# A change to a kernel

A Trainium2 kernel in Tile. Each change is traced through the code before it is run; then its result is given, and at the end why.

## The inputs

From the reference program:

~~~python
D_MODEL = 1024
BATCH = 1
SEQ = 512
DEPTH = 2
CTX_LEN = 256
GRID_W = 64
N_HEADS = 8
QK_NOPE = 64
QK_ROPE = 32
V_DIM = 64
Q_LORA = 256
KV_LORA = 256
ROPE_THETA = 10000.0
Q_BLOCK = 128
ATTN_SCALE = 1.0 / math.sqrt(QK_NOPE + QK_ROPE)
CONV_WIDTH = 512
CONV_K = 3
S5_WIDTH = 512
S5_GROUP = 16
S5_GROUPS = S5_WIDTH // S5_GROUP
S5_STATE = 64
DT_MIN = 1e-3
DT_MAX = 1e-1
N_BRANCH = 3
D_FF = 4 * D_MODEL
EPS = 1e-6
OFF_Q = 0
OFF_KV = OFF_Q + Q_LORA
OFF_PE = OFF_KV + KV_LORA
OFF_CB = OFF_PE + QK_ROPE
OFF_CC = OFF_CB + CONV_WIDTH
OFF_CX = OFF_CC + CONV_WIDTH
OFF_S5 = OFF_CX + CONV_WIDTH
OFF_G = OFF_S5 + S5_WIDTH
IN_COLS = OFF_G + N_BRANCH * D_MODEL
kernel_name = 'hybrid_mla_shortconv_s5_dit_block'
~~~

The reference program's inputs, by name, type and shape:

~~~text
x: float32 [1, 512, 1024]
c: float32 [1, 1024]
ctx: float32 [1, 256, 1024]
c_ctx: float32 [1024]
ada_w: float32 [2, 1024, 6144]
ada_b: float32 [2, 6144]
norm_mix: float32 [2, 1024]
w_in: float32 [2, 1024, 5664]
mla_q_norm: float32 [2, 256]
mla_w_uq: float32 [2, 256, 768]
mla_kv_norm: float32 [2, 256]
mla_w_ukv: float32 [2, 256, 1024]
mla_w_o: float32 [2, 512, 1024]
conv_w: float32 [2, 3, 512]
conv_w_out: float32 [2, 512, 1024]
s5_a_re: float32 [2, 2, 32, 64]
s5_a_im: float32 [2, 2, 32, 64]
s5_log_dt: float32 [2, 2, 32]
s5_b_re: float32 [2, 2, 32, 64, 16]
s5_b_im: float32 [2, 2, 32, 64, 16]
s5_c_re: float32 [2, 2, 32, 16, 64]
s5_c_im: float32 [2, 2, 32, 16, 64]
s5_d: float32 [2, 512]
s5_w_glu: float32 [2, 512, 2048]
w_out: float32 [2, 1024, 1024]
norm_mlp: float32 [2, 1024]
mlp_w1: float32 [2, 1024, 4096]
mlp_w2: float32 [2, 4096, 1024]
norm_final: float32 [1024]
~~~

## The kernel

This version passes the check below. Parts that the changes do not touch are left out, as marked.

~~~python
import math
from contextlib import ExitStack
import numpy as np
import concourse.bass as bass
import concourse.tile as tile
from concourse import mybir
from concourse._compat import with_exitstack
F32 = mybir.dt.float32
F32R = mybir.dt.float32r
I32 = mybir.dt.int32
AF = mybir.ActivationFunctionType
OP = mybir.AluOpType
AX = mybir.AxisListType
PSUM = bass.MemoryType.PSUM
DRAM = bass.MemoryType.DRAM
D = 1024
KD = D // 128
NL = 512
NCX = 256
NTOK = NL + NCX
HEADS = 8
G = 32
CH = 16
T = 8
NCHUNK = NTOK // T
NCC = NCX // T
DFF = 4096
EPS = 1e-6
O_Q, O_KV, O_PE, O_CB, O_CC, O_CX, O_S5, O_G = 0, 256, 512, 544, 1056, 1568, 2080, 2592
SCALE = 1.0 / math.sqrt(96.0)
MAGIC = 12582912.0
V_MIX, V_MLP, V_CONV, V_Q, V_KV, V_C = 0, 16, 32, 56, 60, 64
NVEC = 80
NSLAB = 39
NWR, NWH = 5, 4
# ... lines 36 to 48 stand in the diff
                  s5_log_dt, s5_b_re, s5_b_im, s5_c_re, s5_c_im, s5_d, s5_w_glu, w_out, norm_mlp, mlp_w1,
                  mlp_w2, norm_final, rope, out, dbg=None):
    nc = tc.nc
    mark = dbg or (lambda *a: None)
    cst = ctx.enter_context(tc.tile_pool(name="cst", bufs=1))
    big = ctx.enter_context(tc.tile_pool(name="big", bufs=1))
    wpool = ctx.enter_context(tc.tile_pool(name="wts", bufs=2))
    slabs = ctx.enter_context(tc.tile_pool(name="slabs", bufs=NSLAB))
    sm = ctx.enter_context(tc.tile_pool(name="sm", bufs=2))
    psum = ctx.enter_context(tc.tile_pool(name="psum", bufs=2, space=PSUM))
    dram = ctx.enter_context(tc.tile_pool(name="dram", bufs=1, space=DRAM))
    def slab(name, dt=F32):
        return slabs.tile([128, NTOK], dt, name=name, tag="slab")
    def psA(name="psA"):
        return psum.tile([128, 1024], F32, name=name, tag="psA", bufs=2)
    def psB(name="psB"):
        return psum.tile([128, 512], F32, name=name, tag="psB", bufs=4)
    def psN(n):
        return psA() if n > 512 else psB()
    def f32(ap):
        return ap.bitcast(F32)
    ident = cst.tile([128, 128], F32, name="ident")
    nc.gpsimd.memset(ident, 0.0)
    nc.gpsimd.affine_select(ident[:], ident[:], compare_op=OP.not_equal, fill=1.0, base=0,
# ... lines 73 to 76 left out
    for o, src, n in ((V_MIX, norm_mix, 16), (V_MLP, norm_mlp, 16), (V_CONV, conv_w, 24), (V_Q, mla_q_norm, 4),
                      (V_KV, mla_kv_norm, 4), (V_C, c, 8), (V_C + 8, c_ctx, 8)):
        s = src if len(src.shape) == 1 else src.rearrange(
            {2: "a b -> (a b)", 3: "a b c -> (a b c)"}[len(src.shape)])
        nc.sync.dma_start(rows[o:o + n, 0:128], s.rearrange("(n p) -> n p", p=128))
    nc.sync.dma_start(rows[0:96, 128:256], ada_b.rearrange("l (n p) -> (l n) p", p=128))
    ptv = psB()
    nc.tensor.transpose(ptv[:, 0:NVEC], rows[0:NVEC, 0:128], ident[0:NVEC, 0:NVEC])
    nc.tensor.transpose(ptv[:, 128:224], rows[0:96, 128:256], ident[0:96, 0:96])
# ... lines 86 to 89 left out
    cz = cst.tile([128, KD, 32], F32, name="cz")
    nc.vector.memset(cz, 0.0)
    sgc = sm.tile([128, 16], F32, name="sgc")
    nc.scalar.activation(sgc, vec[:, V_C:V_C + 16], AF.Sigmoid)
    nc.vector.tensor_mul(cz[:, :, 0:2].rearrange("p k s -> p s k"),
                         vec[:, V_C:V_C + 16].rearrange("p (s k) -> p s k", s=2),
                         sgc.rearrange("p (s k) -> p s k", s=2))
    asp = [dram.tile([4, 128, NTOK], F32, name=f"asp{l}") for l in range(2)]
    xsp = dram.tile([KD, 128, NTOK], F32, name="xsp")
    vsp = [dram.tile([4, 128, NTOK], F32, name=f"vsp{l}") for l in range(2)]
    zsc = [dram.tile([G, 128, NCHUNK], F32, name=f"zsc{l}") for l in range(2)]
    ysc = [dram.tile([G, 128, NCHUNK], F32, name=f"ysc{l}") for l in range(2)]
# ... lines 102 to 109 stand in the diff
        return wpool.tile([128, 1024], F32R, name="wl", tag="wl", bufs=NWH)
    class Weights:
        def __init__(self, n, loads):
            self.n, self.loads = n, loads
        def load(self):
            self.raw = wraw()
            self.loads(self.raw)
        def split(self):
            self.hi, self.lo = whi(), wlo()
            nc.scalar.activation(self.hi[:, :self.n], self.raw[:, :self.n], AF.Copy)
            look.get("lo", nc.vector).tensor_sub(self.lo[:, :self.n], self.raw[:, :self.n], f32(self.hi[:, :self.n]))
        def cols(self, o, stride, nk):
            return [[w[:, o + k * stride:o + k * stride + 128] for k in range(nk)] for w in (self.hi, self.lo)]
    def block(src):
        nk, ncol = src.shape[0] // 128, src.shape[1]
        return Weights(nk * ncol, lambda raw: nc.sync.dma_start(
            raw[:, :nk * ncol].rearrange("p (k c) -> p k c", k=nk), src.rearrange("(k p) c -> p k c", p=128)))
    steps = []
    look = {"load": 4, "split": 2, "cap": 4}
    def step(fn, w=None, hold=False):
        steps.append((fn, w, hold))
    def emit():
        ws = [w for _, w, _ in steps if w is not None]
        done = {"load": 0, "split": 0, "live": 0}
        c = -1
        def ahead():
            while done["load"] < min(len(ws), c + 1 + look["load"]):
                ws[done["load"]].load()
                done["load"] += 1
            while done["split"] < len(ws) and (done["split"] <= c or (
                    done["split"] <= c + look["split"] and done["live"] < look["cap"])):
                if done["split"] == done["load"]:
                    break
                ws[done["split"]].split()
                done["split"] += 1
# ... lines 145 to 157 left out
    class Background:
# ... lines 159 to 162 left out
        def step(self, n=1):
            while n > 0 and self.q:
                try:
                    next(self.q[0])
# ... lines 167 to 172 left out
    def staged(items, *stages):
        st = [dict() for _ in items]
        for t in range(len(items) + len(stages) - 1):
            for s in reversed(range(len(stages))):
                if 0 <= t - s < len(items):
                    stages[s](items[t - s], st[t - s])
            yield
    def segs(nt):
        return ((0, NL),) if nt == NL else ((0, NL), (NL, NTOK))
    def mm_hi(ps, w, ah, sg, o=0):
# ... lines 183 to 187 left out
    def mm_lo(ps, w, al, sg, o=0):
# ... lines 189 to 191 left out
                nc.tensor.matmul(ps[:, s - o:e - o], w[0][k], al[k][:, s:e], start=False, stop=(k == n - 1))
    def mm3(ps, w, ah, al, sg, o=0):
        mm_hi(ps, w, ah, sg, o)
        mm_lo(ps, w, al, sg, o)
    def split(src, hi, lo):
        nc.scalar.activation(hi, src, AF.Copy)
        nc.vector.tensor_sub(lo, src, f32(hi))
    modT = [cst.tile([128, 48, 2], F32, name=f"mod{l}") for l in range(2)]
# ... lines 200 to 216 stand in the diff
    def ada_out(i, st):
        l, n, _ = i
        pt = psB()
        for b in range(2):
            nc.tensor.transpose(pt[:, b * 128:(b + 1) * 128], st["ev"][:, b * 128:(b + 1) * 128], ident)
        dst = modT[l][:, 2 * n:2 * n + 2, :]
        nc.vector.reduce_sum(dst, pt[:, 0:256].rearrange("p (b j r) -> p b r j", b=2, j=4)[:, :, 0:2, :], axis=AX.X)
        nc.vector.tensor_add(dst, dst, adab[:, l, 2 * n:2 * n + 2, None].to_broadcast([128, 2, 2]))
        if n // 4 in (1, 4):
            w, k = n // 16, 2 * (n % 4)
# ... lines 227 to 234 stand in the diff
        nc.vector.tensor_scalar(v, ss, scale, EPS, op0=OP.mult, op1=OP.add)
        nc.vector.tensor_scalar(y.bitcast(I32), v.bitcast(I32), -0.5, 1597463007.0, op0=OP.mult, op1=OP.add)
        for _ in range(3):
            nc.vector.tensor_mul(t, y, y)
            nc.vector.scalar_tensor_tensor(t, t, -0.5, v, op0=OP.mult, op1=OP.mult)
            nc.vector.scalar_tensor_tensor(y, t, 1.5, y, op0=OP.add, op1=OP.mult)
        return y
    def col_stats(acc, s, e, scale):
        ps = psB()
# ... lines 244 to 247 left out
        return rsqrt_(ps[:, 0:2 * n].rearrange("p (j t) -> p j t", t=2)[:, :, 0], n, scale)
    def bcast(r, n):
        ps = psN(n * 128)
        for j in range(n):
            nc.tensor.transpose(ps[:, j * 128:(j + 1) * 128], r[:, j:j + 1].to_broadcast([128, 128]), ident)
        return ps
    def modulate(l, w, X, rb, segments, xh, xl, ks=range(KD), lag=MLAG):
        sh = modT[l][:, 24 * w:24 * w + 8, :]
        ts = {}
        def hi(k):
            t = ts[k] = slab("t")
            for s, e, i in segments:
                nc.vector.scalar_tensor_tensor(t[:, s:e], X[:, k, s:e], amod[l][:, w, k, i:i + 1], rb(s, e),
                                               op0=OP.mult, op1=OP.mult)
                nc.scalar.activation(xh[k][:, s:e], t[:, s:e], AF.Identity, bias=sh[:, k, i:i + 1])
                if k % 2:
                    nc.scalar.activation(t[:, s:e], t[:, s:e], AF.Identity, bias=sh[:, k, i:i + 1])
        def lo(k):
            t = ts.pop(k)
            for s, e, i in segments:
                if k % 2:
                    nc.gpsimd.tensor_sub(xl[k][:, s:e], t[:, s:e], f32(xh[k][:, s:e]))
                else:
                    nc.vector.scalar_tensor_tensor(xl[k][:, s:e], t[:, s:e], sh[:, k, i:i + 1],
                                                   f32(xh[k][:, s:e]), op0=OP.add, op1=OP.subtract)
        ks = list(ks)
        for i in range(len(ks) + lag):
            if i < len(ks):
                hi(ks[i])
            if i >= lag:
                lo(ks[i - lag])
    def sq_acc(acc, src, s, e, first):
        if first:
            nc.scalar.activation(acc[:, s:e], src, AF.Square)
        else:
            q = slab("sq")
            nc.scalar.activation(q[:, s:e], src, AF.Square)
            nc.vector.tensor_add(acc[:, s:e], acc[:, s:e], q[:, s:e])
    arec = [cst.tile([128, 2, 2, G], F32, name=f"arec{l}") for l in range(2)]
# ... lines 287 to 292 stand in the diff
                              src[l].rearrange("d g p -> g d p"))
        nc.sync.dma_start(rw[64:96, 0:16], s5_d[l].rearrange("(g c) -> g c", c=CH))
        pt = psB()
        nc.tensor.transpose(pt[:, 0:64], rw[0:64, 0:128], ident[0:64, 0:64])
        nc.tensor.transpose(pt[0:16, 128:160], rw[64:96, 0:16], ident[64:96, 64:96])
        wk, pw = slab("s5wk"), slab("s5pw")
        nt_ = [0]
        def tl(n=1):
            o = nt_[0]
            nt_[0] += n * G
            assert nt_[0] <= NTOK
            return wk[:, o:o + n * G]
        ar, ai, dT, dt, mag, sn, cs, den, s_, c_, m_, u_ = (tl() for _ in range(12))
        ta, tb = tl(4), tl(4)
        z, n, r, q = (ta[:, i * G:i * G + G] for i in range(4))
        z2, n2, r2, q2 = (tb[:, i * G:i * G + G] for i in range(4))
        P = pw[:, 0:576].rearrange("p (k m g) -> p k m g", k=9, m=2)
        fr, fi, dTk = (pw[:, 576 + G * i:576 + G * i + G] for i in range(3))
        ve.tensor_copy(ar, pt[:, 0:32])
        ve.tensor_copy(ai, pt[:, 32:64])
        ve.tensor_copy(dTk[0:16], pt[0:16, 128:160])
        for dd in range(2):
            nc.sync.dma_start(dt[64 * dd:64 * dd + 64], s5_log_dt[l, dd].partition_broadcast(64))
        def weave(*chains):
            chains = list(chains)
            while chains:
                for c_ in list(chains):
                    if next(c_, c_) is c_:
                        chains.remove(c_)
        def exp_(o, src, z, n, r, q):
            yield ve.tensor_scalar(z, src, -87.0, 88.0, op0=OP.max, op1=OP.min)
# ... lines 324 to 327 left out
            yield ve.tensor_scalar(q, r, 1.0 / 5040, None, op0=OP.mult)
            for f in (720, 120, 24, 6, 2, 1):
                yield ve.scalar_tensor_tensor(q, q, 1.0 / f, r, op0=OP.add, op1=OP.mult)
            yield ve.tensor_scalar(n.bitcast(I32), n, 127.0, 8388608.0, op0=OP.add, op1=OP.mult)
            yield ve.scalar_tensor_tensor(o, q, 1.0, n, op0=OP.add, op1=OP.mult)
        def den_():
            yield ve.tensor_mul(den, ar, ar)
# ... lines 335 to 340 stand in the diff
        def mag_():
            yield ve.tensor_mul(mag, dt, ar)
            yield from exp_(mag, mag, z2, n2, r2, q2)
        def angle():
            yield ve.tensor_mul(z, dt, ai)
            yield ve.tensor_scalar(n, z, 2.0 / math.pi, MAGIC, op0=OP.mult, op1=OP.add)
            yield ve.tensor_scalar(n, n, MAGIC, None, op0=OP.subtract)
# ... lines 348 to 391 left out
        def cmul(*a, **k):
            for _ in cmul_(*a, **k):
                pass
        ve.tensor_mul(P[:, 1, 0], mag, cs)
        ve.tensor_mul(P[:, 1, 1], mag, sn)
        gp.memset(P[:, 0, 0], 1.0)
        gp.memset(P[:, 0, 1], 0.0)
        def powers():
            for i, k in ((1, 1), (2, 2), (4, 4)):
                v = lambda t: t[:, 0:k * G].rearrange("p (k g) -> p k g", k=k)
                a = [P[:, i, m, None, :].to_broadcast([128, k, G]) for m in range(2)]
                yield from cmul_(P[:, i + 1:i + 1 + k, 0], P[:, i + 1:i + 1 + k, 1], *a, P[:, 1:1 + k, 0],
                                 P[:, 1:1 + k, 1], s=(v(ta), v(tb)))
        def factor():
            ni = P[:, 1, 1]
            yield ve.tensor_scalar(m_, P[:, 1, 0], -1.0, None, op0=OP.add)
            yield ve.tensor_mul(mag, ni, ar)
            yield ve.tensor_mul(c_, ni, ai)
            yield ve.tensor_mul(s_, m_, ar)
            yield ve.tensor_mul(u_, m_, ai)
            yield ve.tensor_add(s_, s_, c_)
            yield ve.tensor_sub(mag, mag, u_)
            yield ve.tensor_mul(fr, s_, den)
            yield ve.tensor_mul(fi, mag, den)
        weave(powers(), factor())
        A = arec[l]
        for m in range(2):
            gp.tensor_copy(A[:, 0, m], P[:, 8, 0])
# ... lines 420 to 512 stand in the diff
    SEG1 = ((0, 256), (256, NL))
    E = {}
    def new_xn():
        E["xh"], E["xl"] = [slab("xh", F32R) for _ in range(KD)], [slab("xl", F32R) for _ in range(KD)]
# ... lines 517 to 522 stand in the diff
        xt = wraw()
        src = x[0, j * 128:(j + 1) * 128] if j < 4 else ctx_in[0, (j - 4) * 128:(j - 3) * 128]
        nc.sync.dma_start(xt, src)
        pt = psA()
        for k in range(KD):
            nc.tensor.transpose(pt[:, k * 128:(k + 1) * 128], xt[:, k * 128:(k + 1) * 128], ident)
        if j % 3 == 2:
            nc.vector.tensor_copy(X[:, :, j * 128:(j + 1) * 128], pt.rearrange("p (k t) -> p k t", k=KD))
        else:
# ... lines 532 to 543 stand in the diff
            for p, (wp, ap) in enumerate(((0, 0), (1, 0), (0, 1))):
# ... lines 545 to 566 stand in the diff
    bg.add(prep0)
    def rot_cols(v, o):
        s = v[:, :, o:o + 32].rearrange("p k (a b f) -> p k a b f", a=2, b=2)
        d = v[:, :, o + 32:o + 64].rearrange("p k (a b f) -> p k a b f", a=2, b=2)
        for a in range(2):
            nc.gpsimd.tensor_scalar(d[:, :, a, 0], s[:, :, a, 1], -1.0, None, op0=OP.mult)
            nc.gpsimd.tensor_copy(d[:, :, a, 1], s[:, :, a, 0])
    def roped(d, t):
        nc.gpsimd.tensor_mul(t[64:96, 0:NL], d[96:128, 0:NL], ropt[96:128, :])
        nc.gpsimd.tensor_mul(d[64:96, 0:NL], d[64:96, 0:NL], ropt[64:96, :])
        nc.gpsimd.tensor_add(d[64:96, 0:NL], d[64:96, 0:NL], t[64:96, 0:NL])
    def first_blocks(blocks, SEG, xargs, done):
        l, w, acc = xargs
        ps = {}
        def hi(i):
            def f(wt):
                ps[i] = psA()
                mm_hi(ps[i], wt.cols(0, 128, KD), E["xh"], SEG[:1])
            return f
        def mid():
            E["rc"] = col_stats(E[acc], *SEG[1], 1.0 / D)
# ... lines 588 to 590 left out
        def rest(release):
            s, e = SEG[1]
            rb = bcast(E["rc"], (e - s) // 128)
            modulate(l, w, E["X"], lambda a, b: rb[:, 0:b - a], [(s, e, 1 if s >= NL else 0)], E["xh"], E["xl"])
            for i in range(2):
                mm_lo(ps[i], blocks[i].cols(0, 128, KD), E["xl"], SEG[:1])
            for i in range(2):
                mm3(ps[i], blocks[i].cols(0, 128, KD), E["xh"], E["xl"], SEG[1:])
# ... lines 599 to 601 left out
    def layer(l):
        nt = NTOK if l == 0 else NL
        sg = segs(nt)
        sgA = segs(NTOK)
        SEG = SEG0 if l == 0 else SEG1
        nq = nt // 128
        win = lambda o: block(w_in[l, :, o:o + 128])
# ... lines 609 to 611 left out
        def win_mm(w, sgm):
            ps = psN(sgm[-1][1])
            mm3(ps, w.cols(0, 128, KD), E["xh"], E["xl"], sgm)
# ... lines 615 to 627 left out
        def lat_norm(nm, vcol, ntm):
            rb = bcast(L[nm][3], ntm // 128)
            hs, ls = [], []
            for t in range(2):
# ... lines 632 to 636 left out
                split(z[:, :ntm], h[:, :ntm], lo[:, :ntm])
# ... lines 638 to 643 left out
        def spill_x():
            for k in range(KD):
                nc.sync.dma_start(xsp[k], E["X"][:, k])
            if l == 0:
                bg.step(PR[1])
        if l == 0:
            step(lambda: [lat_in("kv", i, NTOK)(kvp[i]) for i in range(2)])
        else:
            first_blocks([win(O_KV), win(O_KV + 128)], SEG0, (l, 0, "acc"),
                         [lat_in("kv", 0, NTOK), lat_in("kv", 1, NTOK)])
        step(spill_x)
        bgq = (lambda: bg.step(PR[1])) if l == 0 else (lambda: None)
        step(lat_step("q", 0, nt, sg), win(O_Q))
        step(lambda: (lat_stats("kv", NTOK), bgq()))
        step(lat_step("q", 1, nt, sg), win(O_Q + 128))
        step(lambda: (lat_norm("kv", V_KV, NTOK), bgq()))
        def pe_load(raw):
            rv = raw.rearrange("p (k c) -> p k c", k=KD)
            nc.gpsimd.memset(rv[:, :, 0:64], 0.0)
            nc.sync.dma_start(rv[:, :, 64:96], w_in[l, :, O_PE:O_PE + 32].rearrange("(k p) c -> p k c", p=128))
            rot_cols(rv, 64)
        def pe_mm(w):
            ps = win_mm(w, sgA)
            KQ = L["KQ"] = big.tile([128, KD, NTOK], F32R, name="KQ", tag="X")
            L["pe"], rt = slab("pe"), slab("rt")
            nc.scalar.activation(L["pe"][64:128], ps[64:128, 0:NTOK], AF.Copy)
            roped(L["pe"], rt)
            L["KT"] = [KQ[:, i] for i in range(4)] + [slab("kt", F32R) for _ in range(4)]
        def pe_split():
            KT, pe = L["KT"], L["pe"]
            for i in range(4):
                nc.scalar.activation(KT[2 * i][64:96, :], pe[64:96], AF.Copy)
# ... lines 676 to 678 left out
        def s5_in(t):
            def f(w):
                ps = win_mm(w, sgA)
                z = slab("z")
                zv = z.rearrange("p (i c) -> p i c", i=T)
                nc.scalar.activation(zv[:, ::-1, NCC:], ps[:, 0:NL].rearrange("p (c i) -> p i c", i=T), AF.Copy)
                nc.vector.tensor_copy(zv[:, ::-1, 0:NCC], ps[:, NL:NTOK].rearrange("p (c i) -> p i c", i=T))
                for g in range(8):
                    nc.sync.dma_start(zsc[l][t * 8 + g].rearrange("(i h) c -> h i c", i=T), zv[16 * g:16 * g + 16])
            return f
        s5w = [win(O_S5 + t * 128) for t in range(4)]
        step(s5_in(0), s5w[0])
        step(lambda: (lat_norm("q", V_Q, nt), pe_split(), bgq(), look.update(load=1, split=1)))
        step(s5_in(1), s5w[1])
        def conv_c(w):
            ps = win_mm(w, sg)
            L["zc"] = slab("zc")
            nc.scalar.activation(L["zc"][:, :nt], ps[:, :nt], AF.Copy)
# ... lines 697 to 721 left out
        conv_blocks[3:3] = [(s5_in(2), s5w[2])]
        conv_blocks[7:7] = [(s5_in(3), s5w[3])]
# ... lines 724 to 727 left out
        def values_load(h):
            def f(raw):
                rv = raw[:, 0:512].rearrange("p (k h c) -> p k h c", k=2, h=4)
                for k in range(2):
                    nc.sync.dma_start(rv[:, k], wkv[:, k, h:h + 4, 64:128])
            return Weights(512, f)
        def values(h):
            def f(w):
# ... lines 736 to 739 left out
                for tp in range(3):
                    ps = psB()
                    for t2 in range(2):
                        tt = 2 * tp + t2
                        for k in range(2):
                            for i, (a, w_) in enumerate(((kvh, vh), (kvl, vh), (kvh, vl))):
# ... lines 746 to 749 left out
                    for i in range(4):
                        o = vt[h + i].rearrange("p (t m c) -> p t m c", t=6, m=2)[:, 2 * tp:2 * tp + 2]
                        nc.scalar.activation(o[:, :, 0], pv[:, :, i], AF.Copy)
                        nc.vector.tensor_sub(o[:, :, 1], pv[:, :, i], f32(o[:, :, 0]))
            return f
        def keys_load(h):
            def f(raw):
                rv = raw[:, 0:256].rearrange("p (k h c) -> p k h c", k=2, h=2)
# ... lines 758 to 770 left out
        def queries_load(h):
            def f(raw):
                rv = raw[:, 0:256].rearrange("p (k c) -> p k c", k=2)
# ... lines 774 to 786 left out
        units = [(0, range(6)), (1, range(6))] + ([(2, range(4, 6))] if l == 0 else [])
        def scores(h, half, kts):
            k0, k1 = kts[0] * 128, kts[-1] * 128 + 128
# ... lines 790 to 799 left out
                st = sm.tile([128, 2], F32, name="st", bufs=4)
# ... lines 801 to 807 left out
        def turned(kts, P):
            out_ = []
            for kp in range(0, len(kts), 2):
                pt = psB()
# ... lines 812 to 876 left out
        if l == 0:
            step(lambda: (bg.drain(), bg.add(ada(0, range(8, 24)))))
# ... lines 879 to 909 left out
        def drive_mm(q, st):
            if q == 0:
                E["W"] = big.tile([128, 2, G, NCHUNK], F32, name="W", tag="X")
            W = E["W"]
            for m in range(2):
# ... lines 915 to 919 left out
                wv = W[:, m, 4 * q:4 * q + 4]
# ... lines 921 to 933 left out
        def recur():
# ... lines 935 to 937 left out
            W = E["W"]
# ... lines 939 to 979 left out
        def branch(b, wsrc, after, late=None):
# ... lines 981 to 1001 left out
        def read_load(q, st):
# ... lines 1003 to 1009 left out
            W = E["W"]
            st["so"] = slab("so")
            sv = st["so"].rearrange("p (m g c) -> p m g c", m=2, g=4)
            wv = W[:, :, 4 * q:4 * q + 4]
# ... lines 1014 to 1069 left out
        def s5_ready():
            bg.drain()
            L["b"] = ([], [])
            for t in range(4):
                a, b = slab("gh", F32R), slab("gl", F32R)
                split(L["ge"][t][:, :nt], a[:, :nt], b[:, :nt])
                L["b"][0].append(a)
                L["b"][1].append(b)
        def glu_w(ft):
            def f(raw):
                rv = raw.rearrange("p (z k c) -> p z k c", z=2, k=4)
                for z in range(2):
                    nc.sync.dma_start(rv[:, z], s5_w_glu[l, :, z * D + ft * 128:z * D + ft * 128 + 128].rearrange(
# ... lines 1083 to 1098 left out
        def merged(fts):
            M = L.setdefault("mhl", ([], []))
            for ft in fts:
                a, b = slab("mh", F32R), slab("ml", F32R)
                split(m[ft][:, :nt], a[:, :nt], b[:, :nt])
                M[0].append(a)
                M[1].append(b)
        def load_x():
            E["X"] = new_x()
            for k in range(KD):
                nc.sync.dma_start(E["X"][:, k, :nt], xsp[k][:, :nt])
# ... lines 1110 to 1113 left out
        for ft in range(KD):
            step(glu(ft), glu_w(ft))
            if ft + GA[l] < KD:
# ... lines 1117 to 1119 left out
            if ft == KD - 2:
                step(lambda: merged(range(KD - 2)))
            elif ft == KD - 1:
                step(lambda: merged(range(KD - 2, KD)))
        tag('wout')
        def residual(ft, ps, w, s, e):
            i = 1 if s >= NL else 0
            X = E["X"]
            nc.vector.scalar_tensor_tensor(X[:, ft, s:e], ps, modT[l][:, 8 * w + ft, i:i + 1], X[:, ft, s:e],
                                           op0=OP.mult, op1=OP.add)
        def wout(ft):
            def f(w):
                ps = psN(nt)
                mm3(ps, w.cols(0, 128, KD), *L["mhl"], sg)
                if ft == 0:
                    E["acc"] = slab("acc")
                for s, e in sg:
                    residual(ft, ps[:, s:e], 2, s, e)
                sq_acc(E["acc"], E["X"][:, ft, :nt], 0, nt, ft == 0)
            return f
        def last_blocks(blocks, cols, acts, w, with_acc, nxt):
            def part(i, si, wt):
                s, e = SEG[si]
                for ft, o, stride, nk in cols[i]:
                    ps = psB()
                    mm3(ps, wt.cols(o, stride, nk), *acts(), SEG[si:si + 1], o=s)
                    residual(ft, ps[:, 0:e - s], w, s, e)
                    if with_acc:
                        sq_acc(E["acc"], E["X"][:, ft, s:e], s, e, ft == 0)
# ... lines 1149 to 1154 left out
        def norm_steps(ln, w):
            def a():
                E["r0"] = col_stats(E["acc"], *SEG[0], 1.0 / D)
            def b():
                s, e = SEG[0]
                rb = bcast(E["r0"], (e - s) // 128)
                new_xn()
                modulate(ln, w, E["X"], lambda a, b: rb[:, 0:b - a], [(s, e, 0)], E["xh"], E["xl"])
            return [a, b, None, None]
        for ft in range(4):
            step(wout(ft), block(w_out[l, :, ft * 128:(ft + 1) * 128]))
        last_blocks([block(w_out[l, :, ft * 128:(ft + 1) * 128]) for ft in range(4, KD)],
                    [[(ft, 0, 128, KD)] for ft in range(4, KD)], lambda: L["mhl"], 2, True, norm_steps(l, 1))
        tag('mlp')
        NF = 4
        NCK = DFF // (128 * NF)
        w1 = lambda c: block(mlp_w1[l, :, c * 128:(c + 1) * 128])
        H = {}
        def relu2(c):
            def f(ps):
# ... lines 1175 to 1178 left out
                split(r[:, :nt], a[:, :nt], b[:, :nt])
# ... lines 1180 to 1201 left out
        w2 = lambda cc, fp: block(mlp_w2[l, cc * NF * 128:(cc + 1) * NF * 128, fp * 256:(fp + 1) * 256])
        first_blocks([w1(0), w1(1)], SEG, (l, 1, "acc"), [relu2(0), relu2(1)])
        if l == 0:
            step(lambda: (bg.add(s5_prep(1)), bg2.add(ada(1, range(24)))))
        for c in range(2, NF):
            step(up(c), w1(c))
        for cc in range(NCK):
            if cc + 1 < NCK:
                step(up((cc + 1) * NF), w1((cc + 1) * NF))
                for fp in range(KD // 2):
                    step(down(cc, fp), w2(cc, fp))
                for c in range(1, NF):
                    step(up((cc + 1) * NF + c), w1((cc + 1) * NF + c))
        tag('tail')
        step(lambda: (bg.drain(), bg2.drain()))
        cols = [[(2 * fp + i, i * 128, 256, NF) for i in range(2)] for fp in range(KD // 2)]
        last = [w2(NCK - 1, fp) for fp in range(KD // 2)]
        if l == 0:
            step(lambda: E.update(acc=slab("acc")))
            last_blocks(last, cols, acts(NCK - 1), 5, True, norm_steps(1, 0))
        else:
            def final(j, part):
                def f():
                    if part == 0:
                        if j == 0:
                            E["nf"] = wraw()
                            nc.sync.dma_start(E["nf"], norm_final.partition_broadcast(128))
                        pt = E["pt", j] = psA()
                        for k in range(KD):
                            nc.tensor.transpose(pt[:, k * 128:(k + 1) * 128], E["X"][:, k, j * 128:(j + 1) * 128],
                                                ident)
                        junk = slab("junk")
                        ss = sm.tile([128, 2], F32, name="ssf")
                        nc.scalar.activation(junk[:, 0:512], pt[:, 0:512], AF.Square, accum_out=ss[:, 0:1])
                        nc.scalar.activation(junk[:, 0:512], pt[:, 512:1024], AF.Square, accum_out=ss[:, 1:2])
                        nc.vector.tensor_add(ss[:, 0:1], ss[:, 0:1], ss[:, 1:2])
                        r = rsqrt_(ss[:, 0:1], 1, 1.0 / D)
                        o = wraw()
                        nc.vector.scalar_tensor_tensor(o, pt, r, E["nf"], op0=OP.mult, op1=OP.mult)
# ... lines 1241 to 1248 left out
_INS = ["x", "c", "ctx", "c_ctx", "ada_w", "ada_b", "norm_mix", "w_in", "mla_q_norm", "mla_w_uq", "mla_kv_norm",
        "mla_w_ukv", "mla_w_o", "conv_w", "conv_w_out", "s5_a_re", "s5_a_im", "s5_log_dt", "s5_b_re", "s5_b_im",
        "s5_c_re", "s5_c_im", "s5_d", "s5_w_glu", "w_out", "norm_mlp", "mlp_w1", "mlp_w2", "norm_final"]
def rope_table():
    t = np.arange(NL)
# ... lines 1254 to 1256 left out
    ang = np.broadcast_to(ang, (NL, 2, 2, 8)).reshape(NL, 32)
    return np.ascontiguousarray(np.concatenate([np.cos(ang), np.sin(ang)], 1).T.astype(np.float32))
def kernel(**inputs):
    import concourse.bacc as _bacc
    from concourse.bass_utils import run_bass_kernel_spmd as _run
    nc = _bacc.Bacc("TRN2", target_bir_lowering=False, num_devices=1)
    arrays, args = {}, []
    for name in _INS + ["rope"]:
        a = rope_table() if name == "rope" else np.ascontiguousarray(inputs[name])
        arrays[f"in_{name}_dram"] = a
        args.append(nc.dram_tensor(f"in_{name}_dram", a.shape, mybir.dt.from_np(a.dtype), kind="ExternalInput").ap())
    args.append(nc.dram_tensor("out_0_dram", (1, NL, D), F32, kind="ExternalOutput").ap())
    with tile.TileContext(nc) as tc:
        hybrid_kernel(tc, *args)
    r = _run(nc, [arrays], core_ids=[0])
    return r.results[0]["out_0_dram"]
~~~

## The check

Each version is built for the chip and then run in the instruction-level simulator with its race detector on. The run must end, and the outputs must be finite and agree with the reference within bounds. A version can fail by a data race, a semaphore race, a deadlock, NaN or inf, wrong values, a read of memory that it has not written, or a refusal by the build. The simulator fills memory that was never written with NaN and refuses most reads of bytes that still belong to an earlier tile. Tile gives a tile its slot at its first write; tiles of one tag take their slots in the order in which the code first writes them, while other ready work may be reordered; a deadlock over slots is found when the kernel is built.

## Change 1, to the kernel above

~~~diff
--- before.py
+++ after.py
@@ -36,13 +36,13 @@
 RCUT = (30, 95)
 RSTEP = 12
 NB = 3
-KVL = 6
+AW = 3
 LOP = (0, 1)
 MLAG = 4
 GA = (4, 4)
 DSTEP = 4
 RWAIT = (3, 3)
-PR = (2, 5)
+PR = (1, 3)
 @with_exitstack
 def hybrid_kernel(ctx: ExitStack, tc: tile.TileContext, x, c, ctx_in, c_ctx, ada_w, ada_b, norm_mix, w_in,
                   mla_q_norm, mla_w_uq, mla_kv_norm, mla_w_ukv, mla_w_o, conv_w, conv_w_out, s5_a_re, s5_a_im,
@@ -102,8 +102,6 @@
     tab = [dram.tile([128, G, 5, 128], F32, name=f"tab{l}") for l in range(2)]
     def wraw():
         return wpool.tile([128, 1024], F32, name="wr", tag="wr", bufs=NWR)
-    def wextra():
-        return wpool.tile([128, 1024], F32, name="we", tag="wl", bufs=NWH)
     def whi():
         return wpool.tile([128, 1024], F32R, name="wh", tag="wh", bufs=NWH)
     def wlo():
@@ -200,17 +198,20 @@
     amod = [cst.tile([128, 2, KD, 2], F32, name=f"amod{l}") for l in range(2)]
     def ada_load(i, st):
         l, n, early = i
-        st["raw"] = [wextra() if early and q else wraw() for q in range(2)]
-        for q in range(2):
-            nc.sync.dma_start(st["raw"][q].rearrange("p (k c) -> p k c", k=4),
-                              ada_w[l, q * 512:(q + 1) * 512, n * 256:(n + 1) * 256].rearrange(
-                                  "(k p) c -> p k c", p=128))
+        tiles = [slab("ar") for _ in range(3)] if early else [wraw() for _ in range(2)]
+        per = 3 if early else 4
+        st["raw"] = []
+        for q, t in enumerate(tiles):
+            k0, nk = q * per, min(per, KD - q * per)
+            rv = t[:, 0:nk * 256].rearrange("p (k c) -> p k c", k=nk)
+            nc.sync.dma_start(rv, ada_w[l, k0 * 128:(k0 + nk) * 128, n * 256:(n + 1) * 256].rearrange(
+                "(k p) c -> p k c", p=128))
+            st["raw"] += [rv[:, k] for k in range(nk)]
     def ada_mm(i, st):
         ps = psB()
         for q in range(2):
-            rv = st["raw"][q].rearrange("p (k c) -> p k c", k=4)
             for j in range(4):
-                nc.tensor.matmul(ps[32 * j:32 * j + 32, 0:256], cz[:, 4 * q + j, :], rv[:, j], start=(q == 0),
+                nc.tensor.matmul(ps[32 * j:32 * j + 32, 0:256], cz[:, 4 * q + j, :], st["raw"][4 * q + j], start=(q == 0),
                                  stop=(q == 1), tile_position=(0, 32 * j))
         st["ev"] = sm.tile([128, 256], F32, name="ev", bufs=2)
         nc.scalar.activation(st["ev"], ps[:, 0:256], AF.Copy)
@@ -227,8 +228,8 @@
             o = (V_MIX, V_MLP)[w] + 8 * l + k
             nc.vector.scalar_tensor_tensor(amod[l][:, w, k:k + 2], dst, 1.0,
                                            vec[:, o:o + 2, None].to_broadcast([128, 2, 2]), op0=OP.add, op1=OP.mult)
-    def ada(l, units, early=False):
-        return staged([(l, n, early) for n in units], ada_load, ada_mm, ada_out)
+    def ada(l, units):
+        return staged([(l, n, False) for n in units], ada_load, ada_mm, ada_out)
     def rsqrt_(ss, n, scale):
         w = sm.tile([128, 3, 8], F32, name="rs", bufs=4)
         v, y, t = w[:, 0, :n], w[:, 1, :n], w[:, 2, :n]
@@ -287,6 +288,18 @@
     def s5_prep(l):
         ve = nc.vector
         gp = nc.gpsimd
+        cur = {}
+        def inputs(g8):
+            e1, e2 = cur["next"] = (slab("s5e"), slab("s5f"))
+            gs = slice(g8, g8 + 8)
+            for dd in range(2):
+                h = slice(64 * dd, 64 * dd + 64)
+                for m, src in enumerate((s5_b_re, s5_b_im)):
+                    nc.sync.dma_start(e1[h, 128 * m:128 * m + 128].rearrange("p (g c) -> p g c", g=8),
+                                      src[l, dd, gs].rearrange("g p c -> p g c"))
+            for m, src in enumerate((s5_c_re, s5_c_im)):
+                nc.sync.dma_start(e2[:, 128 * m:128 * m + 128].rearrange("n (d p) -> n d p", d=2),
+                                  src[l, :, gs].rearrange("d g c p -> (g c) d p"))
         rw = slab("s5rows")
         for m, src in enumerate((s5_a_re, s5_a_im)):
             nc.sync.dma_start(rw[32 * m:32 * m + 32, 0:128].rearrange("g (d p) -> g d p", d=2),
@@ -335,6 +348,7 @@
             yield ve.tensor_mul(u_, ai, ai)
             yield ve.tensor_add(den, den, u_)
             yield ve.reciprocal(den, den)
+        inputs(0)
         yield
         weave(exp_(dt, dt, z, n, r, q), den_())
         yield
@@ -420,93 +434,89 @@
         gp.tensor_scalar(A[:, 1, 0], P[:, 8, 1], -1.0, None, op0=OP.mult)
         gp.tensor_copy(A[:, 1, 1], P[:, 8, 1])
         yield
+        pa, pbt = slab("s5pa"), slab("s5pb")
         Pv = P.rearrange("p k m g -> p m g k")
-        w1, w2, w3 = (slab(f"s5w{i}") for i in range(3))
-        sets = [(slab("s5x"), slab("s5y")) for _ in range(NB)]
-        w6 = slab("s5t")
-        pc = w2[:, 0:160].rearrange("p (m g s) -> p m g s", m=2, g=8)
-        pb = w2[:, 160:288].rearrange("p (m g s) -> p m g s", m=2, g=8)
-        bz = [w2[:, 288 + 96 * i:384 + 96 * i].rearrange("p (m n) -> p m n", m=2) for i in range(NB)]
-        gp.memset(w2[:, 0:288 + 96 * NB], 0.0)
-        br, bi, cr, cn, bbr, bbi = (w1[:, 128 * i:128 * i + 128].rearrange("p (g c) -> p g c", g=8) for i in range(6))
-        kbs = {}
-        def inputs(g8):
-            gs = slice(g8, g8 + 8)
-            for dd in range(2):
-                h = slice(64 * dd, 64 * dd + 64)
-                nc.sync.dma_start(br[h], s5_b_re[l, dd, gs].rearrange("g p c -> p g c"))
-                nc.sync.dma_start(bi[h], s5_b_im[l, dd, gs].rearrange("g p c -> p g c"))
-                for m, src in enumerate((s5_c_re, s5_c_im)):
-                    nc.sync.dma_start(w3[:, 128 * m + 64 * dd:128 * m + 64 * dd + 64],
-                                      src[l, dd, gs].rearrange("g c p -> (g c) p"))
+        pc, pb = (t[:, 0:512].rearrange("p (m g s) -> p m g s", m=2, g=G) for t in (pa, pbt))
+        nc.scalar.activation(pc[0:64], Pv[0:64, :, :, 1:9], AF.Copy)
+        nc.scalar.activation(pc[64:128], Pv[64:128, :, :, 8:0:-1], AF.Copy)
+        nc.scalar.activation(pb[0:64], Pv[0:64, :, :, 0:8], AF.Copy)
+        nc.scalar.activation(pb[64:128], Pv[64:128, :, :, 7::-1], AF.Copy)
+        ff = pa[:, 512:608].rearrange("p (i g) -> p i g", i=3)
+        nc.scalar.activation(ff, pw[:, 576:672].rearrange("p (i g) -> p i g", i=3), AF.Copy)
+        sets = [(slab("s5u"), slab("s5v")) for _ in range(NB)]
+        tmp, bzt = slab("s5t"), slab("s5bz")
+        bz = bzt.rearrange("p (g m n) -> p g m n", g=8, m=2)
+        gp.memset(bzt, 0.0)
         def eight(g8):
-            gs = slice(g8, g8 + 8)
+            e1, e2 = cur["next"]
             pt = psB()
             for m in range(2):
-                nc.tensor.transpose(pt[:, m * 128:(m + 1) * 128], w3[:, 128 * m:128 * m + 128], ident)
-            nc.scalar.activation(w1[:, 256:384], pt[:, 0:128], AF.Copy)
-            nc.scalar.activation(w1[:, 384:512], pt[:, 128:256], AF.Copy, scale=-1.0)
-            gp.tensor_copy(pc[0:64, :, :, 0:9], Pv[0:64, :, gs])
-            gp.tensor_copy(pc[64:128, :, :, 1:10], Pv[64:128, :, gs, ::-1])
-            gp.tensor_copy(pb[0:64], Pv[0:64, :, gs, 0:8])
-            gp.tensor_copy(pb[64:128], Pv[64:128, :, gs, 7::-1])
-            bc = lambda a: a[:, gs, None].to_broadcast([128, 8, CH])
-            tm = [w3[:, 256 + 128 * i:384 + 128 * i].rearrange("p (g c) -> p g c", g=8) for i in range(2)]
-            cmul(bbr, bbi, br, bi, bc(fr), bc(fi), tm)
-        def tables(g, st):
+                nc.tensor.transpose(pt[:, m * 128:(m + 1) * 128], e2[:, 128 * m:128 * m + 128], ident)
+            nc.scalar.activation(e1[:, 256:384], pt[:, 0:128], AF.Copy)
+            nc.scalar.activation(e1[:, 384:512], pt[:, 128:256], AF.Copy, scale=-1.0)
+            v = [e1[:, 128 * i:128 * i + 128].rearrange("p (g c) -> p g c", g=8) for i in range(6)]
+            tm = [e2[:, 256 + 128 * i:384 + 128 * i].rearrange("p (g c) -> p g c", g=8) for i in range(2)]
+            bc = lambda i: ff[:, i, g8:g8 + 8, None].to_broadcast([128, 8, CH])
+            cmul(v[4], v[5], v[0], v[1], bc(0), bc(1), tm)
+            for m in range(2):
+                nc.scalar.activation(bz[0:64, :, m, 0:16], v[4 + m][0:64], AF.Copy)
+                nc.scalar.activation(bz[64:128, :, m, 32:48], v[4 + m][64:128], AF.Copy)
+            cur["c"], cur["b"] = v[2:4], v[4:6]
+        def tables(u, st):
+            g = 2 * u
             gg = g % 8
             if gg == 0:
                 eight(g)
-            w4, w5 = sets[g % NB]
-            v2 = lambda t, o, k: t[:, o:o + k * CH].rearrange("p (s c) -> p s c", s=k)
-            pcb = lambda m: pc[:, m, gg, :, None].to_broadcast([128, 10, CH])
-            cb = lambda a: a[:, gg, None, :].to_broadcast([128, 10, CH])
-            c0, c1 = (v2(w4, 320 + 160 * i, 10) for i in range(2))
-            x0, x1 = (v2(w6, 320 * (g % 2) + 160 * i, 10) for i in range(2))
-            gp.tensor_mul(x0, pcb(0), cb(cr))
-            gp.tensor_mul(x1, pcb(1), cb(cn))
-            gp.tensor_mul(c1, pcb(0), cb(cn))
-            ve.tensor_mul(c0, pcb(1), cb(cr))
+            U, V = sets[u % NB]
+            st["c"], st["b"] = cur["c"], cur["b"]
+            four = lambda t, o: t[:, o:o + 256].rearrange("p (g s c) -> p g s c", g=2, s=8)
+            pick = lambda t: [t[:, 0:512].rearrange("p (g m s c) -> p g m s c", g=2, m=2, s=8)[:, :, m]
+                              for m in range(2)]
+            pw_ = lambda t, m: t[:, m, g:g + 2, :, None].to_broadcast([128, 2, 8, CH])
+            ch = lambda a: a[:, gg:gg + 2, None, :].to_broadcast([128, 2, 8, CH])
+            (cr, cn), (c0, c1) = (ch(a) for a in st["c"]), pick(U)
+            x0, x1 = four(U, 512), four(V, 512)
+            gp.tensor_mul(x0, pw_(pc, 0), cr)
+            gp.tensor_mul(x1, pw_(pc, 1), cn)
+            gp.tensor_mul(c1, pw_(pc, 0), cn)
+            ve.tensor_mul(c0, pw_(pc, 1), cr)
             gp.tensor_sub(c1, c1, c0)
             gp.tensor_add(c0, x0, x1)
-            for m, a in enumerate((bbr, bbi)):
-                nc.scalar.activation(bz[g % NB][0:64, m, 0:16], a[0:64, gg], AF.Copy)
-                nc.scalar.activation(bz[g % NB][64:128, m, 32:48], a[64:128, gg], AF.Copy)
-            pbb = lambda m: pb[:, m, gg, :, None].to_broadcast([128, 8, CH])
-            bb = lambda a: a[:, gg, None, :].to_broadcast([128, 8, CH])
-            d0, d1, x0, x1 = (v2(w5, 128 * i, 8) for i in range(4))
-            cmul(d0, d1, pbb(0), pbb(1), bb(bbr), bb(bbi), s=(x0, x1))
-            if gg == 7 and g < G - 1:
-                inputs(g + 1)
-        def taps(g, st):
-            w4, w5 = sets[g % NB]
-            pt = psB()
-            for m in range(2):
-                nc.tensor.transpose(pt[:, m * 128:m * 128 + 128], w5[:, 128 * m:128 * m + 128], ident)
-            pk = pt[:, 256:416]
-            for m in range(2):
-                nc.tensor.matmul(pk[0:48], bz[g % NB][:, m], w4[:, 320 + 160 * m:480 + 160 * m], start=(m == 0),
-                                 stop=(m == 1))
-            wv = w4[:, 0:640].rearrange("p (m n) -> p m n", m=4)[:, :, 16:144]
-            nc.scalar.activation(wv[:, 0:2], pt[:, 0:256].rearrange("p (m n) -> p m n", m=2), AF.Copy)
-            nc.sync.dma_start(tab[l][:, g, 0:4, :], wv)
-            if g % 3 == 0:
-                kbs[0] = slab("kb")
-            kb3 = kbs[0][0:16, 0:720].rearrange("p (g n) -> p g n", g=3)
-            kb = kb3[:, g % 3]
-            nc.scalar.activation(kb[:, 0:128], pk[32:48, 32:160], AF.Copy)
-            nc.scalar.activation(kb[:, 128:240], pk[0:16, 16:128], AF.Copy)
-            ve.tensor_add(kb[:, 112:128], kb[:, 112:128], pk[0:16, 0:16])
-            ve.scalar_tensor_tensor(kb[:, 112:128], ident[0:16, 0:16], dTk[0:16, g:g + 1], kb[:, 112:128],
-                                    op0=OP.mult, op1=OP.add)
-            if g % 3 == 2 or g == G - 1:
-                n = g % 3 + 1
-                for i in range(T):
-                    nc.sync.dma_start(tab[l][16 * i:16 * i + 16, g - n + 1:g + 1, 4, :],
-                                      kb3[:, 0:n, i * 16:(8 + i) * 16])
-        inputs(0)
+            cmul(*pick(V), pw_(pb, 0), pw_(pb, 1), *(ch(a) for a in st["b"]), s=(four(tmp, 0), four(tmp, 256)))
+            if gg == 4 and g + 4 < G:
+                inputs(g + 4)
+        def taps(u, st):
+            g = 2 * u
+            U, V = sets[u % NB]
+            pt, pk = psB(), psB()
+            for i in range(4):
+                nc.tensor.transpose(pt[:, i * 128:i * 128 + 128], V[:, 128 * i:128 * i + 128], ident)
+            center = pk[0:16, 256:288].rearrange("p (g c) -> p g c", g=2)
+            for i in range(2):
+                for m in range(2):
+                    nc.tensor.matmul(pk[0:48, 128 * i:128 * i + 128], bz[:, (g + i) % 8, m],
+                                     U[:, 256 * i + 128 * m:256 * i + 128 * m + 128], start=(m == 0), stop=(m == 1))
+                for m in range(2):
+                    nc.tensor.matmul(center[:, i], st["b"][m][:, (g + i) % 8], st["c"][m][:, (g + i) % 8],
+                                     start=(m == 0), stop=(m == 1))
+            nc.scalar.activation(V[:, 0:512], pt, AF.Copy)
+            for o, t in ((0, V), (2, U)):
+                nc.sync.dma_start(tab[l][:, g:g + 2, o:o + 2, :],
+                                  t[:, 0:512].rearrange("p (g m n) -> p g m n", g=2, m=2))
+            kbt = slab("kb")
+            kb = kbt[0:16, 0:480].rearrange("p (g n) -> p g n", g=2)
+            pkv = pk[:, 0:256].rearrange("p (g n) -> p g n", g=2)
+            nc.scalar.activation(kb[:, :, 0:112], pkv[32:48, :, 16:128], AF.Copy)
+            nc.scalar.activation(kb[:, :, 128:240], pkv[0:16, :, 0:112], AF.Copy)
+            for i in range(2):
+                ve.scalar_tensor_tensor(kb[:, i, 112:128], ident[0:16, 0:16], ff[0:16, 2, g + i:g + i + 1],
+                                        center[:, i], op0=OP.mult, op1=OP.add)
+            for i in range(2):
+                w = kb[:, i, 0:128]
+                w = bass.AP(tensor=w.tensor, offset=w.offset, ap=[list(w.ap[0]), [16, T], [1, 128]])
+                nc.sync.dma_start(tab[l][:, g + i, 4, :].rearrange("(i c) n -> c i n", i=T), w)
         yield
-        yield from staged(list(range(G)), tables, *[lambda g, st: None] * (NB - 2), taps)
+        yield from staged(list(range(G // 2)), tables, *[lambda u, st: None] * (NB - 2), taps)
     def new_x(dt=F32):
         return big.tile([128, KD, NTOK], dt, name="X", tag="X")
     SEG0 = ((0, NL), (NL, NTOK))
@@ -517,6 +527,8 @@
     mark('setup')
     prep0 = s5_prep(0)
     next(prep0)
+    first = [(0, n, True) for n in (0, 4, 1, 5, 2, 6, 3, 7)]
+    ast = [dict() for _ in range(8)]
     X = E["X"] = new_x()
     ss0 = sm.tile([128, 8], F32, name="ss0", bufs=1)
     for j in range(6):
@@ -532,12 +544,21 @@
             nc.scalar.activation(X[:, :, j * 128:(j + 1) * 128], pt.rearrange("p (k t) -> p k t", k=KD), AF.Copy)
         junk = whi()
         nc.scalar.activation(junk, xt, AF.Square, accum_out=ss0[:, j:j + 1])
-        next(prep0)
+        if 0 < j < 5:
+            next(prep0)
+    kvw = [block(w_in[0, :, O_KV + i * 128:O_KV + (i + 1) * 128]) for i in range(2)]
+    for u in range(8):
+        if u == AW:
+            for w in kvw:
+                w.load()
+        ada_load(first[u], ast[u])
+    next(prep0)
     rb0 = slab("rb0")
     nc.scalar.activation(rb0, bcast(rsqrt_(ss0[:, 0:6], 6, 1.0 / D), 6)[:, 0:NTOK], AF.Copy)
     new_xn()
-    kvw = [block(w_in[0, :, O_KV + i * 128:O_KV + (i + 1) * 128]) for i in range(2)]
     kvp = [psA() for _ in range(2)]
+    def mod0(k):
+        modulate(0, 0, X, lambda s, e: rb0[:, s:e], [(0, NL, 0), (NL, NTOK, 1)], E["xh"], E["xl"], (k, k + 1), 0)
     def kv_part(k):
         for i in range(2):
             w, a = kvw[i].cols(0, 128, KD), (E["xh"][k], E["xl"][k])
@@ -545,22 +566,24 @@
                 for s, e in SEG0:
                     nc.tensor.matmul(kvp[i][:, s:e], w[wp][k], a[ap][:, s:e], start=(k == 0 and p == 0),
                                      stop=(k == KD - 1 and p == 2))
-    for t, _ in enumerate(ada(0, (0, 4, 1, 5, 2, 6, 3, 7), True)):
-        if t == 1:
-            for w in kvw:
-                w.load()
-        if t == 2:
-            for w in kvw:
-                w.split()
-        if t in (3, 5, 7, 9):
-            modulate(0, 0, X, lambda s, e: rb0[:, s:e], [(0, NL, 0), (NL, NTOK, 1)], E["xh"], E["xl"],
-                     (t - 3, t - 2), 0)
+    for w in kvw:
+        w.split()
+    for u in range(8):
+        ada_mm(first[u], ast[u])
+        if u > 0:
+            ada_out(first[u - 1], ast[u - 1])
+        if u in (2, 4, 6):
+            mod0(u - 2)
         for _ in range(PR[0]):
             next(prep0)
-        if t >= KVL and (t - KVL) % 2 == 0:
-            kv_part(t - KVL)
-            kv_part(t - KVL + 1)
-    for k in range(10 - KVL + (10 - KVL) % 2, KD):
+        if u >= 4 and u % 2 == 0:
+            kv_part(u - 4)
+            kv_part(u - 3)
+    ada_out(first[7], ast[7])
+    mod0(6)
+    for k in range(4, KD):
+        if k % 2 == 0:
+            next(prep0)
         kv_part(k)
     ropt = cst.tile([128, NL], F32, name="ropt")
     nc.sync.dma_start(ropt[64:128, :], rope)
~~~

### Trace

1. The diff, hunk by hunk.
- Constants: KVL goes, AW=3 comes, PR becomes (1, 3).
- `wextra` (tag "wl") goes.
- `ada_load`/`ada_mm`: early units take three "slab" tiles ("ar") instead of raw tiles; `st["raw"]` becomes a list of eight slices.
- `ada` loses `early`.
- `s5_prep`: `inputs` moves to the top and fills a fresh slab pair s5e/s5f; it is called before the first yield.
- The S5 table build: slabs s5pa, s5pb, three s5u/s5v pairs, s5t, s5bz; 16 two-group units; two PSUM tiles per `taps`; an overlapping-source DMA into `tab`.
- Prologue: all eight early loads are issued ahead, then eight matmul/out/modulate trips.

2. `ada_load`. Early: per=3, so q=0,1,2 give k0=0,3,6 and nk=3,3,2. The widest tile holds 3*256=768=NTOK columns. Eight slices result, and `st["raw"][4 * q + j]` covers 0..7. Non-early: per=4, nk=4,4, 1024 columns. This closes.

3. Does modulation run before its scales exist? `first` has n = 0,4,1,5,2,6,3,7. At u=2 `ada_out` has handled n=0 and n=4, and `mod0(0)` uses k=0,1. At u=4, n=1,5 are done for k=2,3; at u=6, n=2,6 for k=4,5; `ada_out(first[7])` precedes `mod0(6)`. `kv_part` takes 0,1 at u=4, 2,3 at u=6, then 4..7 in the tail. Every k runs once, with start at k=0 and stop at k=7.

4. Can 39 slab slots deadlock? At most 24 "ar" tiles are written ahead. With the table setup done, the others are the pairs s5e/s5f, then s5pa, s5pb, s5bz and rb0: about 30. Each trip frees three "ar". At u=2, if the staged part starts with u=0: 10 table slabs, two input pairs (4), rb0, 15 "ar", 4 xh/xl, plus one or two transient tiles, about 36. At u=4: 15+9+8 plus transients, about 35. If the staged part starts two ticks earlier, the total stays about 37. The number of yields in the left-out lines is not printed, but no alignment tried reaches 40.

5. Input pairs. `inputs(g + 4)` runs at g=4,12,20, giving 8,16,24; g=28 is excluded by `g + 4 < G`. `eight` takes `cur["next"]` at g=0,8,16,24. Columns: B in 0:256, C in 256:512, the scaled B in 512:768 of s5e; raw C in 0:256 and temporaries in 256:512 of s5f. All read bytes are written first, and `st["c"], st["b"]` keep the older group's views for the late stage.

6. Powers. Forward `pc` holds powers 1..8, backward 8..1. For backward taps, columns 16:128 give powers 7..1; forward columns 0:112 give 1..7. The power-zero tap is now `center`, a product of `st["b"]` and `st["c"]` over all 128 partitions, so both directions sum. This agrees with the old windows `pk[32:48, 32:160]` and `pk[0:16, 16:128]`.

7. PSUM in `taps`. `pk` has regions 0:128, 128:256 and 256:288 in one bank. Each start clears the has_written bits of the 2 KiB bank on its quadrants, as the Trainium skill's "PSUM — Partial Sum Buffer" states. Each group, m=0 then m=1, ends before the next begins, so no open group loses its bits; data stay. `pt` is 512 columns, one bank. This closes.

8. The overlapping DMA source: steps [16, 8], [1, 128] from offset 0 reach 7*16+127=239, inside the 240 columns of `kb[:, i]`. A source may repeat bytes. The destination "(i c) n -> c i n" names each element once.

9. The new copy `nc.scalar.activation(ff, pw[:, 576:672].rearrange(...), AF.Copy)`. Who wrote all of columns 576:672? They are `fr` (576:608), `fi` (608:640) and `dTk` (640:672). `factor()` writes `fr` and `fi` with `yield ve.tensor_mul(fr, s_, den)` and `yield ve.tensor_mul(fi, mag, den)`, on 128 partitions. For `dTk` the only printed write is `ve.tensor_copy(dTk[0:16], pt[0:16, 128:160])`, partitions 0..15. `P` ends at column 576 and overlaps none of it. So partitions 16..127 of columns 640:672 have no printed writer.

10. Does the old reader hide this? It read only `dTk[0:16, g:g+1]`, within what was written. The new copy takes all 128 partitions, although the later read `ff[0:16, 2, ...]` needs just 16. The new read therefore covers 112 partitions by 32 columns that the tile `pw` never received. For layer 0 the slot is early and may be NaN; if reused, it holds an earlier slab's bytes, as is likelier for layer 1. Lines 348-391 are left out; nothing printed suggests that they write `dTk`. The values would not reach `kb`, but the read itself is one the check names.

11. Stage order and `bz`. `staged` with NB=3 has stages `tables`, an empty one, `taps`, run in reverse each tick. At t=4: `taps(2)`, then `tables(4)`, with g=8, gg=0, so `eight(8)` rewrites `bz[0:64, :, m, 0:16]` and `bz[64:128, :, m, 32:48]` for all eight groups. At t=5: `taps(3)`, g=6, reads `bz[:, (g + i) % 8, m]`, slots 6 and 7. Does any copy preserve the old ones? `st` keeps only `c` and `b`; `bz` is a single tile. Slots 6 and 7 now hold B of groups 14 and 15, multiplied by `U` of groups 6 and 7.

12. Extent of step 11: u=3, 7, 11 are hit, so groups 6, 7, 14, 15, 22, 23 in both layers; u=15 has no later `eight`. The off-center taps of those groups are finite and wrong; `center` stays right because it uses `st["b"]`. Tile orders the accesses in program order, so this is no race but a settled wrong value.

13. Other operands. `gp` writes only SBUF; `ve.scalar_tensor_tensor` takes one PSUM tensor, `center[:, i]`. The copies from `pkv[32:48]` into partitions 0..15 repeat the old partition shift. `bz` is zeroed over all 768 columns (8*2*48) before its matmuls, so its gaps 16:32 are zero. These close.

14. Forecast. Two faults stand. The unwritten read of `dTk[16:128]` by the `ff` copy comes in the setup, before any table is built, and needs no particular schedule. The `bz` overwrite comes later, would show only in the final comparison, and is just as certain. The first to be met is the read of memory that was not written; if the simulator lets unused bytes through, wrong values follow.

Verdict before the run: it reads memory that it has not written, or goes out of bounds (chance of passing: 4 in 100).

### Result

The version read memory that it had not written, or went out of bounds.

~~~text
RuntimeError: Attempt to read data for sbuf tensor s5pw_128 (id: 21) accessed memory that's partially uninitialized
~~~

## Trying a fix

Steps 9 and 10 found it: s5pw_128 is the slab `pw`, and the `ff` copy reads partitions 16..127 of `dTk`, which only 0..15 fill. The repair copies `dTk[0:16]` alone, and also ends the `bz` overwrite of steps 11 and 12 by filling `bz` per unit.

~~~diff
--- before.py
+++ after.py
@@ -443,5 +443,6 @@
         nc.scalar.activation(pb[64:128], Pv[64:128, :, :, 7::-1], AF.Copy)
         ff = pa[:, 512:608].rearrange("p (i g) -> p i g", i=3)
-        nc.scalar.activation(ff, pw[:, 576:672].rearrange("p (i g) -> p i g", i=3), AF.Copy)
+        nc.scalar.activation(ff[:, 0:2], pw[:, 576:640].rearrange("p (i g) -> p i g", i=2), AF.Copy)
+        nc.scalar.activation(ff[0:16, 2], dTk[0:16], AF.Copy)
         sets = [(slab("s5u"), slab("s5v")) for _ in range(NB)]
         tmp, bzt = slab("s5t"), slab("s5bz")
@@ -459,7 +460,4 @@
             bc = lambda i: ff[:, i, g8:g8 + 8, None].to_broadcast([128, 8, CH])
             cmul(v[4], v[5], v[0], v[1], bc(0), bc(1), tm)
-            for m in range(2):
-                nc.scalar.activation(bz[0:64, :, m, 0:16], v[4 + m][0:64], AF.Copy)
-                nc.scalar.activation(bz[64:128, :, m, 32:48], v[4 + m][64:128], AF.Copy)
             cur["c"], cur["b"] = v[2:4], v[4:6]
         def tables(u, st):
@@ -470,4 +468,7 @@
             U, V = sets[u % NB]
             st["c"], st["b"] = cur["c"], cur["b"]
+            for m, a in enumerate(st["b"]):
+                nc.scalar.activation(bz[0:64, gg:gg + 2, m, 0:16], a[0:64, gg:gg + 2], AF.Copy)
+                nc.scalar.activation(bz[64:128, gg:gg + 2, m, 32:48], a[64:128, gg:gg + 2], AF.Copy)
             four = lambda t, o: t[:, o:o + 256].rearrange("p (g s c) -> p g s c", g=2, s=8)
             pick = lambda t: [t[:, 0:512].rearrange("p (g m s c) -> p g m s c", g=2, m=2, s=8)[:, :, m]
~~~

The copies now read only written parts of `pw`, and `ff[0:16, 2]` is all that `taps` needs. A pair of `bz` slots is filled at tick u, read by `taps` at u + 2 and refilled at u + 4, so groups 6 and 7 keep their own B. No slab is added. What remains is the slab count near 37 of 39 and the hand-built source pattern for `tab`, neither yet proved by a full run. Chance of passing: 82 in 100.

The patched version passed the check.

The run confirms that the patched version passes; it was not run on a chip. The narrow `ff` copies cure the read. Filling `bz` per unit also keeps the operands of groups 6 and 7 right. Given up are the single copy of three rows and the single `bz` fill per eight groups: four copies in each of 16 units replace four per eight groups.

## Why change 1 failed

The rule, from the check: a copy such as this one may read only bytes that were written, on every partition that its operand covers, whether or not a later instruction uses them. Before the change the narrow write was matched by an equally narrow read, `dTk[0:16, g:g + 1]`, so no unwritten byte was touched.

On a chip this read would do no harm: `ff`'s third row is later read only as `ff[0:16, 2, g + i:g + i + 1]`, which holds the written values.

The trace in hindsight. The forecast was right. Steps 9 and 10 decided it.

Step 14 goes further than the runs: that the `bz` overwrite "would show only in the final comparison" is not shown, since the failing run stopped at the read and the patched version mends both places. Step 11's order does recount: `eight(8)` at t=4 precedes `taps(3)` at t=5.

Step 4's slot totals rested on left-out yields and rough counts; the failing version was itself built and ran up to the read, so it had no slot deadlock, and the patched version, with the same tiles, had none either. Steps 9 and 10 assumed that left-out lines do not write the rest of `dTk`; the message, and the pass once that read was narrowed, agree.

To carry over. When narrow reads are merged into one copy over adjacent columns, check each field's written partitions as well as its columns, since a field written on 16 partitions cannot be read on 128.
